# A change to a kernel

A Trainium2 kernel in raw Bass. Each change is traced through the code before it is run; then its result is given, and at the end why.

## The inputs

From the reference program:

~~~python
D_MODEL = 1024
BATCH = 1
SEQ = 1024
DEPTH = 2
MEM_LEN = 256
MIX_W = D_MODEL
GROUP_W = MIX_W // 4
N_FOX_HEADS = 4
N_SB_HEADS = 4
N_MLA_HEADS = 4
N_MEM_HEADS = 4
HEAD_DIM = GROUP_W // 4
MLA_Q_RANK = 256
MLA_KV_RANK = 128
MLA_NOPE = HEAD_DIM
MLA_ROPE = 32
MLA_V = GROUP_W // N_MLA_HEADS
ROPE_THETA = 10000.0
BLOCK_Q = 128
LN_EPS = 1e-5
RMS_EPS = 1e-6
FOX_FORGET_BIAS_INIT = 3.0
DEEPNORM_ALPHA = (2 * DEPTH) ** 0.25
DEEPNORM_BETA = (8 * DEPTH) ** -0.25
SPLIT_SIZES = (GROUP_W, GROUP_W, GROUP_W, N_FOX_HEADS,
               GROUP_W, GROUP_W, GROUP_W,
               MLA_Q_RANK, MLA_KV_RANK, MLA_ROPE,
               GROUP_W,
               MIX_W)
IN_COLS = sum(SPLIT_SIZES)
DEPTH_2 = 1
HEAD_DIM_2 = 64
ATTN_GROUPS = ((128, 1), (512, 4), (2048, 16))
ATTN_HEADS_PER_GROUP = 4
ATTN_HEADS = ATTN_HEADS_PER_GROUP * len(ATTN_GROUPS)
ATTN_WIDTH = ATTN_HEADS * HEAD_DIM_2
ATTN_OUT_WIDTH = ATTN_HEADS_PER_GROUP * HEAD_DIM_2
ATTN_BLOCK = 128
def setup_inputs(seed=0):
    out = dict(first_inputs(seed))
    for name, value in second_inputs(seed + 1).items():
        if name != "x":
            out[name + "_2"] = value
    return out
def setup_inputs(seed=0):
    import zlib
    import numpy as np
    out = dict(_drawn_inputs(seed))
    spreads = {}
    factors = {'mem': 3.482,
     'mem_ln_g': 8.0,
     'mem_ln_b': 8.0,
     'b_forget': 64.0,
     'mla_q_norm_g': 8.0,
     'w_mla_q_up': 3.08,
     'mla_kv_norm_g': 8.0,
     'w_mem_kv': 3.199,
     'norm_mix_post_2': 3.861,
     'norm_ffn_pre_2': 3.501,
     'norm_ffn_post_2': 4.11,
     'iclr_a0_2': 5.992,
     'k_k_2': 2.959,
     'k_a_2': 2.832,
     'gn_w_2': 3.976,
     'gn_b_2': 8.0}
    for name, (base, spread) in spreads.items():
        noise = np.random.default_rng([zlib.crc32(name.encode()), seed]).standard_normal(out[name].shape)
        drawn = base * np.exp(spread * noise) if base else spread * noise
        out[name] = __import__('jax').numpy.asarray(drawn.astype(out[name].dtype))
    for name, factor in factors.items():
        out[name] = (out[name] * factor).astype(out[name].dtype)
    return out
~~~

## The kernel

This version passes the check below. Parts that the changes do not touch are left out, as marked.

~~~python
from contextlib import ExitStack
import numpy as np
import concourse.bass as bass
from concourse import mybir
F32 = mybir.dt.float32
F32R = mybir.dt.float32r
I32 = mybir.dt.int32
ALU = mybir.AluOpType
ACT = mybir.ActivationFunctionType
AX = mybir.AxisListType
P = 128
D = 1024
S = 1024
KT = D // P
NT = S // P
# ... lines 16 to 24 left out
class Stage:
    def __init__(self, k, name):
# ... lines 27 to 29 left out
        self.before = k.stages[-1].sems if k.stages else []
        k.stages.append(self)
    def sem(self, what):
        s = self.scope.enter_context(self.k.nc.semaphore(f"{self.name}_{what}"))
        self.sems.append(s)
        return s
# ... lines 36 to 41 left out
def loop_edge(k, weights=()):
# ... lines 43 to 49 left out
    while k.stages:
# ... lines 51 to 54 left out
        self.psum = ctx.enter_context(nc.psum_tensor("banks", [P, 8, HALF], F32))
        self.stages = []
        ctx.enter_context(nc.allow_non_contiguous_dma(reason="vectors of gains are laid on the partitions"))
    def sem(self, name):
        return self.ctx.enter_context(self.nc.semaphore(name))
# ... lines 60 to 63 left out
    def over(self, name, shape, at, dt=F32R):
        return self.nc.alloc_sbuf_tensor_at(name, shape, dt, offset=at)
    def twofold(self, name, shape, ctx):
        at = self.next_place()
        value = self.sb(f"{name}_value", shape, ctx=ctx)
        return value, self.over(f"{name}_low", shape, at)
    def bank(self, b, n=HALF, p0=0, p1=P):
# ... lines 71 to 80 left out
        mm = nc.tensor.matmul(out, lhs, rhs, start=(i == 0), stop=(i == len(pairs) - 1))
# ... lines 82 to 101 left out
class SplitWeights:
    def __init__(self, k, high, two, prefix, sources, slots, ctx, more=None):
        self.more = more or {}
        self.k, self.high, self.two, self.src, self.slots = k, high, two, sources, slots
        self.loaded = [ctx.enter_context(k.nc.semaphore(f"{prefix}_loaded_{c}")) for c in range(len(sources))]
    def load(self, eng, c):
        eng.dma_start(self.two[self.slots[c]][0][:, :, 0:self.src[c].shape[-1]], self.src[c]).then_inc(self.loaded[c], 16)
        for at, src in self.more.get(c, ()):
# ... lines 110 to 116 left out
    def split(self, pool, chunks, rounded, done, used=None, first=0):
        nc = self.k.nc
        for n, c in enumerate(chunks):
# ... lines 120 to 130 left out
            last.then_inc(done, 1)
# ... lines 132 to 134 left out
def split_gemm(nc, out, pairs, first=True, last=True):
# ... lines 136 to 141 left out
def split_transpose_stage(k, name, src, high, low, scale=None, shift=None, store=None, prefetch=(), splits=(), w=None):
    value, low = low
    nc = k.nc
    st = Stage(k, name)
# ... lines 146 to 148 left out
    with nc.Block() as block:
        @block.sync
        def _(sp):
            st.clear_previous(sp)
            for c in prefetch:
# ... lines 154 to 168 left out
        def _(act):
            for g in range(2 * KT):
                c = g // 2
                act.wait_ge(turned, g + 1)
                if scale is None:
# ... lines 174 to 191 left out
class Condition:
    def __init__(self, k, a, number, weights, sums, rows):
        self.k, self.number, self.weights, self.sums = k, number, weights, sums
        self.bias = [rows[:, 256 * i:256 * (i + 1)] for i in range(2)]
        self.gain = [rows[:, 512 + 256 * i:768 + 256 * i] for i in range(2)]
# ... lines 197 to 201 left out
        part, at = divmod(self.column(j), D)
# ... lines 203 to 205 left out
        part, at = divmod(self.column(j), D)
        if part in POST_PART:
            return self.k.post_home[POST_PART[part]:POST_PART[part] + 1, at:at + 256]
        row = 8 * MOD_SLOT[part] + at // P
# ... lines 210 to 216 left out
    def loaded_rows(self, j):
        return 16 * sum(2 if self.gain_source(i) is not None else 1 for i in range(j % 2, j + 1, 2))
# ... lines 219 to 221 left out
        at = self.column(j)
        sp.dma_start(self.weights[j % 2], self.ada[:, :, at:at + 256]).then_inc(self.weights_here[j % 2], 16)
    def load_rows(self, sp, j):
        if j >= 2:
            sp.wait_ge(self.rows_away[j % 2], 16 * (j // 2))
        at = self.column(j)
        sp.dma_start(self.bias[j % 2], self.ada_b[0:1, at:at + 256]).then_inc(self.rows_here[j % 2], 16)
        gain = self.gain_source(j)
        if gain is not None:
# ... lines 231 to 294 left out
def project_stage(k, name, groups, w=None, loads=(), prefetch=(), tail=None, nbanks=8, first=0, tail_act=None,
# ... lines 296 to 299 left out
    st = Stage(k, name)
# ... lines 301 to 306 left out
    for g, (c, shape, pairs, who, _) in enumerate(groups):
        last_of[c] = g
        order[who].append(g)
    def region(g):
        p0, p1, n = groups[g][1]
        return k.psum[p0:p1, first + g % nbanks, 0:n]
    with nc.Block() as block:
        @block.sync
        def _(sp):
# ... lines 316 to 332 left out
            for c in prefetch:
# ... lines 334 to 341 left out
        def _(pe):
            seen = set()
            for g, (c, shape, pairs, who, _) in enumerate(groups):
                if c is not None and c not in seen:
# ... lines 346 to 350 left out
                if g >= nbanks:
                    former = groups[g - nbanks][3]
# ... lines 353 to 357 left out
            if quiet:
                g = len(groups) - nbanks
                pe.wait_ge(evac[groups[g][3]], order[groups[g][3]].index(g) + 1)
                hold_clock(k, k.psum[:, first + g % nbanks, 0:P], quiet)
        @block.vector
        def _(dve):
# ... lines 364 to 369 left out
            for i, g in enumerate(order["dve"]):
# ... lines 371 to 373 left out
                groups[g][4](region(g)).then_inc(evac["dve"], 1)
# ... lines 375 to 379 left out
        def _(act):
            if lead_act:
                lead_act(act)
            for i, g in enumerate(order["act"]):
# ... lines 384 to 386 left out
                groups[g][4](region(g)).then_inc(evac["act"], 1)
# ... lines 388 to 401 left out
def moving(nc, who, dst, scale=None):
    if scale is None:
# ... lines 404 to 407 left out
def transpose_stage(k, name, src, dst, channel_tiles, scale=None, shift=None, prefetch=(), w=None):
    nc = k.nc
    st = Stage(k, name)
# ... lines 411 to 413 left out
    with nc.Block() as block:
        @block.sync
        def _(sp):
            st.clear_previous(sp)
            for c in prefetch:
# ... lines 419 to 430 left out
        def _(dve):
            for g in range(1, n, 2):
# ... lines 433 to 435 left out
                if scale is None:
                    nc.vector.tensor_copy(out, k.bank(g % 8)).then_inc(evac["dve"], 1)
                else:
                    nc.vector.tensor_scalar(out, k.bank(g % 8), scale[:, c:c + 1],
                                            shift[:, c:c + 1] if shift is not None else 0.0,
                                            ALU.mult, ALU.add).then_inc(evac["dve"], 1)
        @block.scalar
        def _(act):
            for g in range(0, n, 2):
# ... lines 445 to 447 left out
                if scale is None:
                    nc.scalar.copy(out, k.bank(g % 8)).then_inc(evac["act"], 1)
                else:
                    nc.scalar.activation(out, k.bank(g % 8), ACT.Identity, scale=scale[:, c:c + 1],
                                         bias=shift[:, c:c + 1] if shift is not None else 0.0).then_inc(evac["act"], 1)
def stick_units():
    columns = {(p, half): [(p, half, b) for b in range(4 * half + 4)] for p in range(2) for half in range(2)}
# ... lines 455 to 457 left out
def stick_attention(k, name, qt, kt, values, out, z_bufs, sp_bufs, p_bufs, keep_bufs, w=None, splits=(), late=(), late_load=None):
    nc = k.nc
    st = Stage(k, name)
# ... lines 461 to 464 left out
    units = stick_units()
    N = len(units)
    first = [max(0, P * b - HALF * half) for p, half, b in units]
    diagonal = [b >= 4 * half for p, half, b in units]
    n_diagonal = [sum(diagonal[:u + 1]) for u in range(N)]
    half_rows = (slice(0, 64), slice(64, P))
    values_done, values_moved = st.sem("value_products_done"), st.sem("values_moved")
    faded_before = [sum(1 for x in units[:u + 1] if x[2]) for u in range(N)]
    def z(u):
        return logs(u)
    def logs(u, c0=None, c1=HALF):
        return k.psum[:, 2 * (u % 3):2 * (u % 3) + 2, first[u] if c0 is None else c0:c1]
    def part(bufs, u, c0=None, c1=HALF):
        return bufs[u % len(bufs)].rearrange("p (e n) -> p e n", e=2)[:, :, first[u] if c0 is None else c0:c1]
    def total(u):
        p, half, b = units[u]
        return out(p)[:, half * HALF + first[u]:(half + 1) * HALF]
    with nc.Block() as block:
# ... lines 483 to 488 left out
        def _(pe):
            def do_scores(u):
                if u >= 3:
                    pe.wait_ge(weights_ready, u - 2)
                p, half, b = units[u]
# ... lines 494 to 511 left out
            def do_sum(u):
                p, half, b = units[u]
# ... lines 514 to 537 left out
        def _(act):
# ... lines 539 to 549 left out
            def exponent(u):
                act.wait_ge(tails, u + 1)
                if diagonal[u]:
# ... lines 553 to 569 left out
        def _(dve):
            def softplus(u):
# ... lines 572 to 576 left out
                if diagonal[u]:
# ... lines 578 to 587 left out
            def add(u):
                acc = total(u)
                if units[u][2]:
# ... lines 591 to 604 left out
            for it in range(N + 2):
                if it == 0:
                    value_moves(0)
                if it < N:
                    softplus(it)
                if it == 1:
                    value_moves(2)
                if it >= 2:
                    add(it - 2)
                if it < N and diagonal[it]:
# ... lines 615 to 632 stand in the diff
    blocks = [sum(n for _, n in rows) for _, rows in units]
    pieces = [-(-2 * n // 4) for n in blocks]
    before = [sum(pieces[:u]) for u in range(N + 1)]
    first_col = [2 * sum(len(rows) for _, rows in units[:u]) for u in range(N)]
    half = (slice(0, 64), slice(64, P))
    low, total, inverse = k.rowmax, k.negmax, k.inverse_sum
    def rows_at(u):
        at, found = 0, []
        for i, (t, n) in enumerate(units[u][1]):
# ... lines 642 to 647 stand in the diff
    def slot(e, at, n):
        return k.psum[:, 2 * e:2 * e + 2, :].rearrange("p b n -> p (b n)")[:, at * P:(at + n) * P]
    def cols(buf, u, e, at, n):
        at += e * blocks[u]
        return buf[u % 2][:, at * P:(at + n) * P]
    with nc.Block() as block:
        @block.sync
        def _(sp):
            st.clear_previous(sp)
            if late and prefetch:
                sp.wait_ge(late_done, len(late))
            for c in prefetch:
# ... lines 660 to 665 stand in the diff
            def do_ahead(i):
                chunk, pairs, n, move = ahead[i]
                if i >= 4:
                    pe.wait_ge(ahead_moved, i - 3)
                    pe.wait_ge(w.loaded[chunk], 16)
                gemm(nc, k.bank(4 + i % 4, n), pairs).then_inc(ahead_done, 1)
            def do_scores(u):
# ... lines 673 to 695 stand in the diff
                    c = before[u] + j
                    if j == 0:
                        pe.wait_ge(scaled, 2 * u + 1)
                    if 4 * j + 4 > blocks[u]:
                        pe.wait_ge(scaled, 2 * u + 2)
                    if c >= 2:
                        pe.wait_ge(moved, c - 1)
                    for i in range(4 * j, min(4 * j + 4, n)):
                        mm = nc.tensor.transpose(k.psum[:, 4 + c % 2, i % 4 * P:(i % 4 + 1) * P],
                                                 weights[u % 2][:, i * P:(i + 1) * P], k.ident)
                    mm.then_inc(turned, 1)
            def do_sum(u):
                p = units[u][0]
# ... lines 709 to 713 left out
                for i, t, at, n in rows_at(u):
# ... lines 715 to 719 left out
            for it in range(N + 2):
                if it < N:
                    do_scores(it)
                if it == 0:
                    if late_weights is not None:
# ... lines 725 to 728 left out
                    for i in range(len(ahead)):
                        do_ahead(i)
                if it == 1 and ahead:
                    pe.wait_ge(ahead_moved, len(ahead))
# ... lines 733 to 745 left out
        def _(dve):
            step = Chain(st, dve, "dve_step")
            def row_max(u):
                p = units[u][0]
                for e in range(2):
                    dve.wait_ge(scores_done, 2 * u + e + 1)
                    if diagonal is not None:
                        for i, t, at, n in rows_at(u):
                            s = slot(e, at + n - 1, 1)
                            last = nc.vector.tensor_tensor(s, s, diagonal, ALU.add)
                        last.then_inc(masked, 1)
                        dve.wait_ge(masked, 2 * u + e + 1)
                    if bias is not None and u == p * len(pair_units):
                        dve.wait_ge(bias_here[2 * p + e], 16)
                    for i, t, at, n in rows_at(u):
                        s = slot(e, at, n)
                        if bias is not None:
# ... lines 763 to 767 left out
            def scale(u):
                for e in range(2):
                    dve.wait_ge(exp_done, 2 * u + e + 1)
                    n_rows = len(units[u][1])
                    step(nc.vector.reciprocal(column(inverse, u, e, 0, n_rows), column(total, u, e, 0, n_rows)))
                    for i, t, at, n in rows_at(u):
# ... lines 774 to 776 left out
            def out_move(u):
                p = units[u][0]
                dve.wait_ge(summed, u + 1)
                for i, t, at, n in rows_at(u):
# ... lines 781 to 789 left out
        def _(act):
            nc.scalar.preload_act_table_set("natural_log_exp_and_others")
            def exponent(u, e):
# ... lines 793 to 795 left out
                for i, t, at, n in rows_at(u):
                    last = nc.scalar.activation(cols(weights, u, e, at, n), slot(e, at, n), ACT.Exp, scale=-1.0,
# ... lines 798 to 806 left out
            for it in range(N + 1):
# ... lines 808 to 813 left out
                if it == 0:
# ... lines 815 to 817 left out
                    for i, (chunk, pairs, n, move_ahead) in enumerate(ahead):
                        act.wait_ge(ahead_done, i + 1)
                        move_ahead(k.bank(4 + i % 4, n)).then_inc(ahead_moved, 1)
# ... lines 821 to 824 left out
    half = 16
# ... lines 826 to 836 left out
    q, key = np.arange(P)[:, None], np.arange(P)[None, :]
# ... lines 838 to 843 left out
HEAD_SCALE = 0.125
# ... lines 845 to 847 left out
def common_tensors(k):
# ... lines 849 to 856 left out
    k.causal_add = k.consts[:, P:2 * P]
# ... lines 858 to 860 left out
    k.one = k.sb("one", [P, 1])
# ... lines 862 to 874 left out
    k.sb("before_blocks", [P, 8])
    k.two_base = k.next_place()
CHUNKS = range(20)
(C_FL, C_FQ, C_FK, C_FV, C_SQ, C_SK, C_SV, C_CQ, C_CKV, C_MQ, C_MK, C_MV, C_GATE, _, _, _, C_OUT, _, _, _) = CHUNKS
SLOT_OF = {C_FL: 4, C_FQ: 0, C_FK: 1, C_FV: 3, C_MQ: 0, C_MK: 1, C_MV: 5, C_OUT + 2: 2, C_OUT + 3: 3}
FORGET_COLS = 32
class Holder:
    pass
def first_block(k, a):
    nc = k.nc
# ... lines 885 to 893 stand in the diff
        one_mixed = k.over("first_mixed", [P, KT, S], k.x_at, F32)
        h_high = k.over("h_high", [P, KT, S], k.ht_at)
        two_at = k.next_place()
        two_value, two_low = k.twofold("second", [P, KT, S], own)
        two_mixed = k.over("second_mixed", [P, KT, S], two_at, F32)
        heads_at = k.next_place()
        qt = k.sb("queries", [P, 4, S], ctx=own)
        kt = k.sb("keys", [P, 4, S], ctx=own)
        mixed_high = k.over("mixed_high", [P, KT, S], heads_at)
        low_t = k.over("latents_channel_major", [P, 3, S], low_t_at, F32)
# ... lines 904 to 908 left out
        k.cum_home = nc.dram_tensor("forget_sums_waiting", (4, S), F32, kind="Internal").ap()
        small = k.sb("small_columns", [P, 16], ctx=own)
        def over_slot(i, high_at, two_at):
            shape = [P, KT, 256]
            w_high.append(k.over(f"weights_high_{i}", shape, high_at))
            w_two.append((k.over(f"weights_value_{i}", shape, two_at, F32), k.over(f"weights_low_{i}", shape, two_at)))
        over_slot(2, values_at, scratch_at)
        over_slot(3, scratch_at + 2 * S * 4, scratch_at + 4 * S * 4)
        forget_at = k.next_place()
        w_high.append(k.sb("weights_forget_high", [P, KT, FORGET_COLS], F32R, ctx=own))
# ... lines 919 to 931 stand in the diff
                return a[name][n].rearrange("(kt p) c -> p kt c", p=P)[:, :, c0:c1]
            def columns(name, start, count, rows=rows):
                return [rows(name, start + 256 * i, start + 256 * (i + 1)) for i in range(count)]
            b.W = SplitWeights(k, w_high, w_two, f"layer_{n}_w",
                               [rows("w_in", O_FL, O_FL + FORGET_COLS)] + columns("w_in", O_FQ, 3) + columns("w_in", O_SQ, 3)
                               + columns("w_in", O_CQ, 1) + [rows("w_in", O_CKV, O_KR + 32)] + columns("w_in", O_MQ, 1)
                               + columns("w_mem_kv", 0, 2) + columns("w_in", O_GATE, 4) + columns("w_out", 0, 4),
                               [SLOT_OF[c] if c in SLOT_OF else c % 2 for c in CHUNKS], k.ctx,
                               {C_CKV: [(160 + 32 * i, rows("w_in", O_KR, O_KR + 32)) for i in range(3)]})
            layers.append(b)
# ... lines 942 to 947 left out
def over_tokens(b, c, col, width, half):
    s = slice(half * HALF, (half + 1) * HALF)
    return [(b.W.parts(c, i, col, col + width), (b.h_high[:, i, s], b.h_low[:, i, s])) for i in range(KT)]
def over_columns(b, c, t, col, width, high=None, low=None):
    tok = slice(t * P, (t + 1) * P)
    high, low = (b.h_high, b.h_low) if high is None else (high, low)
    return [((high[:, i, tok], low[:, i, tok]), b.W.parts(c, i, col, col + width)) for i in range(KT)]
def vector_rows(a, rows):
    mu = a["shift_mu_2"][0].rearrange("(r c) -> r c", c=P)
    loads, at = [], 0
    for name in ("norm_mix_pre_2", "norm_ffn_pre_2", None, "decay_w0_2", "iclr_a0_2", "k_k_2", "k_a_2", "r_k_2", "gn_w_2", "gn_b_2"):
        if name is None:
            loads.append((rows[at:at + 24, :], mu[0:24, :]))
# ... lines 961 to 963 left out
        loads.append((rows[at:at + 8, :], src))
        at += 8
    loads.append((rows[96:98, :], mu[24:26, :]))
    return loads
def boundary(k, a, last, b):
    nc = k.nc
    st = Stage(k, f"edge_{b.number if b else DEPTH}")
# ... lines 971 to 991 left out
    if b:
        W = b.W
        for half in range(2):
            fox.append(("logit", half))
# ... lines 996 to 1005 left out
    mem = b is not None and last is None
# ... lines 1007 to 1022 left out
    def bank(g, n=HALF):
# ... lines 1024 to 1027 left out
        half, c, i = g // 16, g // 4 % 4, g % 4
# ... lines 1029 to 1040 left out
    with nc.Block() as block:
        @block.sync
        def _(sp):
            st.clear_previous(sp)
            if last:
# ... lines 1046 to 1049 left out
                if not b:
# ... lines 1051 to 1053 left out
                    for half in range(2):
# ... lines 1055 to 1059 left out
                        tiles = slice(4 * half, 4 * half + 4)
# ... lines 1061 to 1201 left out
        def _(dve):
# ... lines 1203 to 1217 left out
            def moments(half):
                tiles = slice(4 * half, 4 * half + 4)
# ... lines 1220 to 1223 left out
            def invert_root(half):
                tiles = slice(4 * half, 4 * half + 4)
# ... lines 1226 to 1233 left out
            def low(half, c):
                n = 8 * half + c
                s = slice(half * HALF, (half + 1) * HALF)
# ... lines 1237 to 1288 left out
            def mean_square(first, end):
                tiles = slice(first, end)
# ... lines 1291 to 1387 left out
        def _(act):
            def root(half):
                tiles = slice(4 * half, 4 * half + 4)
# ... lines 1391 to 1481 left out
def first_layer(k, a, b):
    nc = k.nc
    mixed, qt, kt, W = b.mixed, b.qt, b.kt, b.W
# ... lines 1485 to 1493 left out
    def paired(dst, c, first_tile, scale=None, engines=("act", "dve")):
        out = []
        for tile in range(2):
            for half in range(2):
                who = engines[half]
                out.append((c, (0, P, HALF), over_tokens(b, c, first_tile * P + tile * P, P, half), who,
# ... lines 1500 to 1507 left out
    pair_attention(k, "fox" + tag, (weight_bufs, turned_bufs), half_of(qt), half_keys(kt), own, pair_tile(0), CAUSAL_UNITS,
                   diagonal=k.causal_add, bias=mixed[:, 2:6, :], bias_here=b.forget_here, splits=(C_SQ, C_SK), w=W,
# ... lines 1510 to 1513 left out
    groups = paired(qt, C_SQ, 0, HEAD_SCALE, ("act", "act")) + paired(kt, C_SK, 0, None, ("act", "act"))
    for t in range(NT - 4):
        groups.append((C_SV, (0, P, 256), over_columns(b, C_SV, t, 0, 256), "act", moving(nc, "act", values[:, t, :])))
    project_stage(k, "sb_project" + tag, groups, W, loads=(C_SV,), splits=(C_SV,), prefetch=(C_CQ,),
# ... lines 1518 to 1524 left out
    def turned_part(p, e):
        h = 2 * p + e
        return slice(32 * h, 32 * h + 32), qt[:, 2, :], kt[:, 2, :]
    mem_queries = (qt[:, 3, :], kt[:, 3, :])
    def mem_query(tile, half):
        rows = mem_queries[tile][:, half * HALF:(half + 1) * HALF]
        return C_MQ, over_tokens(b, C_MQ, tile * P, P, half), HALF, moving(nc, "act", rows, -HEAD_SCALE)
    def mem_key(tile):
        pairs = [(W.value(C_MK)[:, i, tile * P:(tile + 1) * P], b.memt[:, i, :]) for i in range(KT)]
# ... lines 1534 to 1540 stand in the diff
    pair_attention(k, "mem" + tag, (weight_bufs, mem_turned_bufs), mem_half, half_keys(b.mem_keys), own, pair_tile(3), MEM_UNITS,
                   prefetch=(C_GATE + 1,), splits=(C_GATE, C_GATE + 1), w=W, late=mem_values, late_weights=C_MV, quiet=(0, 10))
    gate_stage(k, b, tag)
def low_rank_stages(k, a, b, tag, rider):
    nc, W, layer = k.nc, b.W, b.number
    qt, kt = b.qt, b.kt
    values = b.values
    low = kt[:].rearrange("p a s -> p (a s)")[:, 0:NT * RANKS].rearrange("p (t r) -> p t r", t=NT)
    with ExitStack() as own:
        low_t = b.low_t
# ... lines 1551 to 1555 left out
        sums = b.small[:, 0:16].rearrange("p (t two) -> p t two", two=2)
# ... lines 1557 to 1559 left out
        def lead_sp(sp):
# ... lines 1561 to 1563 left out
            for i in range(2):
                loads.append((up_q[:, i, 0:256].rearrange("p (h c) -> p h c", h=4), q_up[:, i, :, 0:64]))
                loads.append((up_q[:, i, 256:384].rearrange("p (h c) -> p h c", h=4), q_up[:, i, :, 64:96]))
                loads.append((up_kv[:, 256 * i:256 * i + 256].rearrange("p (h c) -> p h c", h=4), kv_up[:, :, 64 * i:64 * i + 64]))
# ... lines 1568 to 1573 left out
        groups = []
        for t in range(NT):
# ... lines 1576 to 1578 left out
            groups.append((C_CQ, (0, P, 256), over_columns(b, C_CQ, t, 0, 256), "act", keep))
        for t in range(NT):
# ... lines 1581 to 1583 left out
            groups.append((C_CKV, (0, P, P), over_columns(b, C_CKV, t, 0, P), "act", keep_kv))
        for half in range(2):
            groups.append((C_CKV, (0, P, HALF), over_tokens(b, C_CKV, P, P, half),
# ... lines 1587 to 1603 left out
        project_stage(k, "latent_project" + tag, groups, W, lead_sp=lead_sp, then_wait=[(arrived, 160)], nbanks=7, rider=rider,
# ... lines 1605 to 1609 left out
    st = Stage(k, "latent_heads" + tag)
# ... lines 1611 to 1715 left out
def gate_stage(k, b, tag):
    nc, W = k.nc, b.W
    mixed = b.mixed
    st = Stage(k, "gate" + tag)
# ... lines 1720 to 1722 left out
    with nc.Block() as block:
        @block.sync
        def _(sp):
# ... lines 1726 to 1728 left out
            for n in range(4):
                sp.wait_ge(products, 4 * (n + 1))
                W.load(sp, C_GATE + 2 + n)
        @block.tensor
        def _(pe):
            for g in range(n_groups):
# ... lines 1735 to 1739 left out
                gemm(nc, k.bank(g % 4), over_tokens(b, C_GATE + c, g // 2 % 2 * P, P, g % 2)).then_inc(products, 1)
            hold_clock(k, k.psum[:, 4, 0:P], 12)
        @block.gpsimd
        def _(pool):
            def used(c):
                if c < C_OUT + 2:
                    pool.wait_ge(products, 4 * (c - 2 - C_GATE + 1))
            W.split(pool, (C_OUT + 2, C_OUT + 3, C_GATE + 2, C_GATE + 3, C_OUT), rounded, split, used)
# ... lines 1748 to 1788 left out
    q, key = np.arange(P)[:, None], np.arange(P)[None, :]
# ... lines 1790 to 1793 left out
def constants_two():
# ... lines 1795 to 1799 left out
    for m in LEVELS:
        below = (a // (2 * m) == b // (2 * m)) & ((a // m) % 2 == 1) & ((b // m) % 2 == 0)
        cols.append(below | (a == b) if m > 1 else below)
# ... lines 1803 to 1808 left out
        self.sem, self.eng, self.n = st.sem(name), eng, 0
# ... lines 1810 to 1815 left out
    st = Stage(k, name)
# ... lines 1817 to 1907 left out
def window_attention(k, qk, vt, weights, turned_buf, parts, masks, oat, clear, w_in, early, late):
    nc = k.nc
    st = Stage(k, "window")
# ... lines 1911 to 1916 left out
    units = [(p, g, run) for p in range(2) for g in range(3) for run in range(2)]
    N = len(units)
    rows_of = [window_rows(g, run) for p, g, run in units]
    blocks = [sum(len(keys) for _, _, keys in r) for r in rows_of]
    pieces = [2 * n // 4 + (1 if 2 * n % 4 else 0) for n in blocks]
    before = [sum(pieces[:u]) for u in range(N + 1)]
    low, total, logs = (k.sb(f"window_{n}", [P, N, 2, 4], ctx=k.window_scope) for n in ("row_min", "row_sum", "row_log"))
    inverse = k.sb("window_row_inverse", [P, 2, 4], ctx=k.window_scope)
    half = (slice(0, 64), slice(64, P))
    outs = [parts[0:3], parts[6:8] + parts[2:3]]
    lses = [parts[3:6], parts[8:10] + parts[5:6]]
    def slot(e, at, n):
        return k.psum[:, 2 * e:2 * e + 2, :].rearrange("p b n -> p (b n)")[:, at * P:(at + n) * P]
# ... lines 1930 to 1936 left out
    with nc.Block() as block:
# ... lines 1938 to 1956 left out
        def _(pe):
            def do_scores(u):
                p, g, run = units[u]
                if u:
                    pe.wait_ge(exp_done, 2 * u)
                for i, (tile, at, keys) in enumerate(rows_of[u]):
                    for e in range(2):
                        mm = nc.tensor.matmul(slot(e, at, len(keys)), by_group(qk[half[e], query_tile(g, p), :], g, tile),
# ... lines 1965 to 1981 left out
            def do_sum(u):
                p, g, run = units[u]
# ... lines 1984 to 2027 left out
        def _(dve):
            step = Chain(st, dve, "dve_step")
            def row_max(u):
                p, g, run = units[u]
                for e in range(2):
                    dve.wait_ge(scores_done, 2 * u + e + 1)
                    for i, (tile, at, keys) in enumerate(rows_of[u]):
                        s = slot(e, at, len(keys))
# ... lines 2036 to 2047 left out
            def out_move(u):
                p, g, run = units[u]
# ... lines 2050 to 2091 left out
        def _(act):
            nc.scalar.preload_act_table_set("natural_log_exp_and_others")
            def exponent(u, e):
# ... lines 2095 to 2097 left out
                for i, (tile, at, keys) in enumerate(rows_of[u]):
                    last = nc.scalar.activation(cols(weights, u, e, at, len(keys)), slot(e, at, len(keys)), ACT.Exp, scale=-1.0,
# ... lines 2100 to 2111 left out
            def lse_move(u):
                p, g, run = units[u]
# ... lines 2114 to 2157 left out
class PairWeights:
# ... lines 2159 to 2170 left out
    def split(self, pool, n):
        s = n % 2
        pool.wait_ge(self.here[s], 16 * (n // 2 + 1))
        parts = [slice(i, i + 2) for i in range(0, KT, 2)]
# ... lines 2175 to 2181 left out
    def products(self, k, n, half):
        t = slice(half * HALF, (half + 1) * HALF)
# ... lines 2184 to 2196 left out
    two = [(k.over(f"window_weights_value_{i}", shape, at + 16 * kb * i + 8 * kb, F32),
            k.over(f"window_weights_low_{i}", shape, at + 16 * kb * i + 8 * kb)) for i in range(2)]
    columns = [256 * c for c in range(W_LOW)] + [O_LOW] + [256 * (W_LOW + g) for g in VALUE_ORDER]
    k.window_w = SplitWeights(k, high, two, "window_w", [w_in[:, :, c:c + 256] for c in columns],
                              [c % 2 for c in range(len(columns))], k.ctx)
def windows(k, a, w_in, mod, oat, scope):
# ... lines 2203 to 2215 left out
    more = k.sb("window_parts", [P, 2, S], ctx=scope)
# ... lines 2217 to 2220 left out
    W = k.window_w
# ... lines 2222 to 2229 left out
    parts.append(TWO_PI - sum(parts))
# ... lines 2231 to 2260 left out
    st = Stage(k, "window_project")
# ... lines 2262 to 2272 left out
    with nc.Block() as block:
# ... lines 2274 to 2304 left out
        def _(pe):
# ... lines 2306 to 2339 left out
            def values(n):
                group, t = divmod(n, NT)
                c, g = W_LOW + 1 + group, n_values + n
# ... lines 2343 to 2345 left out
                tok = slice(t * P, (t + 1) * P)
# ... lines 2347 to 2359 left out
        def _(act):
# ... lines 2361 to 2381 left out
            for n in range(WINDOW_GROUPS * NT - LATE_VALUES):
                group, t = divmod(n, NT)
                g = n_values + n
                act.wait_ge(products, g + 1)
                nc.scalar.copy(vt[:, VALUE_ORDER[group], t, :], k.bank(g % 4, 256)).then_inc(moved, 1)
# ... lines 2387 to 2439 left out
def rwkv_front_banks(groups):
    first = {j: 2 + 2 * i for i, j in enumerate(J_ORDER)}
    return [first[kind] + half if p == 0 and kind in first else (kind in J_ORDER and half) or (kind == "low_a") * 1
            for kind, half, p, _ in groups]
# ... lines 2444 to 2473 left out
class Turns:
    def __init__(self, places):
        self.at = {key: n for n, (*key, _) in enumerate(places) for key in [tuple(key)]}
        self.engine = [engine for *_, engine in places]
        self.count = {}
        seen = {"act": 0, "dve": 0}
        for n, engine in enumerate(self.engine):
# ... lines 2481 to 2484 left out
def rwkv(k, a, w_in, vec, oat, gates, scope):
# ... lines 2486 to 2527 left out
    st = Stage(k, "pairs")
# ... lines 2529 to 2535 left out
        st.sem(n) for n in ("kept", "growth_ready", "decay_ready", "key_norm_ready",
                            "state_ready", "y_root_ready"))
    lx_ready, inv_ready, cum_ready, t_ready, bonus_in, k_ready, key_scaled, a_ready, b_ready, ends_ready = (
        st.sem(n) for n in ("l_and_identity_ready", "first_inverse_ready", "logs_ready", "iclr_term_ready", "bonus_products_ready", "k_ready",
                            "key_scaled", "a_ready", "b_ready", "ends_ready"))
# ... lines 2541 to 2543 left out
        st.sem(n) for n in ("front_sums_rounded", "front_sums_split", "out_sums_rounded", "out_sums_split"))
# ... lines 2545 to 2550 left out
        n, bank = front_at(*key)
# ... lines 2552 to 2564 left out
    rows = (slice(0, 64), slice(64, 128))
# ... lines 2566 to 2576 left out
    with nc.Block() as block:
# ... lines 2578 to 2624 left out
        def _(pe):
# ... lines 2626 to 2638 left out
            def low_rank(p, half):
                s = slice(half * HALF, (half + 1) * HALF)
                if half == 0:
                    pe.wait_ge(low_here[p % 2], 32 * (p // 2 + 1))
                for r, kind in zip(rows, ("low_w", "low_a")):
# ... lines 2644 to 2656 left out
            def first_gates():
                pe.wait_ge(gates.split_done, 1)
                for g, (i, half) in enumerate(EARLY_GATES):
# ... lines 2660 to 2663 left out
                    t = slice(half * HALF, (half + 1) * HALF)
# ... lines 2665 to 2670 left out
            def by_head_ones(key, p, high, low):
                b = back_bank(key, p)
                for half in range(2):
                    s = slice(half * HALF, (half + 1) * HALF)
# ... lines 2675 to 2682 left out
            def wide(key, p, part, lhs, rhs, of_heads, to_heads):
                b = back_bank(key, p)
                for n, h in order[16 * part:16 * part + 16]:
                    src, dst = (h, n % 2) if of_heads else (n % 2, h)
                    o = n // 2 % 4 * P
                    mm = nc.tensor.matmul(k.psum[rows[dst], b + src, o:o + P], lhs(rows[src], n, h), rhs(rows[src], n, h),
                                          start=True, stop=True)
                mm.then_inc(back_done, 1)
            def crossed(key, p, lhs, rhs, of_heads):
                b = back_bank(key, p)
                for n, h in order:
                    src, dst = (h, n % 2) if of_heads else (n % 2, h)
                    o = n // 2 * CHUNK
                    mm = nc.tensor.matmul(k.psum[rows[dst], b + src, o:o + CHUNK], lhs(rows[src], n, h), rhs(rows[src], n, h),
                                          start=True, stop=True)
                mm.then_inc(back_done, 1)
            def straight(key, p, lhs, rhs):
                b = back_bank(key, p)
                for n in range(NCH):
                    for h in range(2):
                        mm = nc.tensor.matmul(k.psum[rows[h], b + n // 8, n % 8 * CHUNK:(n % 8 + 1) * CHUNK],
                                              lhs(rows[h], n, h), rhs(rows[h], n, h), start=True, stop=True)
# ... lines 2705 to 2709 left out
            def slot(x, q0, q1=None):
                if q1 is None:
                    return lambda r, n, h: x[r, at(n, h), q0, :]
                return lambda r, n, h: x[r, at(n, h), q0:q1, :].rearrange("p q c -> p (q c)")
# ... lines 2714 to 2733 left out
            def accumulate(b, n, pairs, first, last):
                for h, r, lhs, rhs in pairs:
                    mm = nc.tensor.matmul(k.psum[rows[h], b + n % 2, n // 2 * CHUNK:(n // 2 + 1) * CHUNK], lhs, rhs,
                                          start=first, stop=last, skip_group_check=True)
                return mm
            def by_token(n, lhs, rhs):
                r = rows[n % 2]
                return [(h, r, lhs(r, n, h), rhs(r, n, h)) for h in range(2)]
            def by_channel(n, lhs, rhs):
                return [(h, rows[h], lhs(rows[h], n, h), rhs(rows[h], n, h)) for h in range(2)]
            def pair(p, fill, fill_last):
# ... lines 2745 to 2768 left out
                for lev in range(1, 6):
# ... lines 2770 to 2774 left out
                    crossed(f"z{lev}", p, slot(lbx, 0), cut_at(inv), False)
                    if lev == 1:
                        wait_freed(pe, "lk1", p)
                        wait_freed(pe, "v_tok", p)
                        crossed("lkv", p, slot(lk, 0), cut_at(v_tok), False)
# ... lines 2780 to 2802 left out
                for i in range(2):
                    wait_freed(pe, f"wu{i}", p)
                    wide(f"gr{i}", p, i, slot(wu, 0), slot(lbx, 1, 3), False, True)
# ... lines 2806 to 2811 left out
                for n in range(NCH - 1):
                    mm = accumulate(sums, n, by_token(n, slot(lbx, 2), slot(wu, 1)), False, n == 0)
                mm.then_inc(state_done, 1)
                ys = back_bank("y", p)
                for n in range(NCH):
                    accumulate(ys, n, by_token(n, cut_at(v_tok), slot(lk, 1)), n < 2, False)
                for n in range(NCH):
                    mm = accumulate(ys, n, by_token(n, slot(wu, 1), slot(lbx, 1)), False, n == 0)
# ... lines 2820 to 2869 left out
        def _(dve):
# ... lines 2871 to 2880 left out
            def add_identity(x, p, done):
                nc.vector.tensor_tensor(x, x, k.eye64.unsqueeze(1).broadcast_to([P, NCH, CHUNK]), ALU.add).then_inc(done, 1)
# ... lines 2883 to 2905 left out
            def logs(p):
                front_freed(dve, "low_w", 1, p)
                for n in range(NCH):
                    s = slice(n * CHUNK, (n + 1) * CHUNK)
# ... lines 2910 to 2958 left out
            for it in range(-1, PAIRS + 1):
# ... lines 2960 to 3003 left out
                if is_back:
# ... lines 3005 to 3007 left out
                    for i in range(2):
                        b = wait_back(dve, f"gr{i}", p)
                        part = slice(8 * i, 8 * i + 8)
# ... lines 3011 to 3057 left out
        def _(act):
            step = Chain(st, act, "act_step")
            nc.scalar.copy(ones[:], k.head_ones).then_inc(front_rounded, 1)
            def move(key, p, dst, src=None):
                b = wait_back(act, key, p)
                nc.scalar.copy(dst, k.banks2(b) if src is None else src(b)).then_inc(back_free["act"], 1)
# ... lines 3064 to 3210 left out
class Gates:
    def __init__(self, k, w_in, oat_at, wr_at, merged_at):
# ... lines 3213 to 3226 left out
        places = (values[0], highs[0], values[1], oat_at)
        self.out = [k.over(f"mix_out_weights_{i}", [P, KT // 2, HALF], at, F32) for i, at in enumerate(places)]
        self.out_low = [k.over(f"mix_out_weights_low_{i}", [P, KT // 2, HALF], at) for i, at in enumerate(places)]
# ... lines 3230 to 3233 left out
    def slot(self, c):
        return 2 if c == 1 else c % 2
    def load(self, sp, c):
        for i, at in enumerate((O_GA, O_GR)):
            sp.dma_start(self.value[self.slot(c)][:, :, i, :], self.w_in[:, :, at + c * P:at + (c + 1) * P]).then_inc(self.here[c % 2], 16)
    def split(self, pool, c):
        nc, s = self.k.nc, self.slot(c)
# ... lines 3241 to 3248 left out
    def split_branch(self, pool, c, rounded, done):
        nc, s = self.k.nc, c % 2
        value = self.branch[s][:, 2:10, :]
        parts = [slice(i, i + 2) for i in range(0, KT, 2)]
# ... lines 3253 to 3258 left out
        last.then_inc(done, 1)
# ... lines 3260 to 3267 left out
def branches(k, a, post, post_at, oat, merged, gates, w_out):
    nc = k.nc
    wbr = a["w_branch_2"][0].rearrange("(kt p) c -> p kt c", p=P)
    st = Stage(k, "branches")
# ... lines 3272 to 3280 left out
    units = [(0, 0), (1, 0), (0, 1), (1, 1)] + [(c, half) for c in range(2, KT) for half in range(2)]
# ... lines 3282 to 3284 left out
    def done_with(c):
        return max(m for m, (chunk, _) in enumerate(units) if chunk == c) + 1
    with nc.Block() as block:
# ... lines 3288 to 3333 left out
        def _(pe):
            def gate(n):
# ... lines 3336 to 3342 left out
                for i in range(2):
                    mm = gemm(nc, k.bank(2 * (n % 4) + i), [((gates.high[gates.slot(c)][:, j, i, :], gates.low[gates.slot(c)][:, j, i, :]),
# ... lines 3345 to 3352 left out
            def of_attention(m):
                c, half = units[m]
# ... lines 3355 to 3358 left out
            def of_rwkv(m):
                c, half = units[m]
# ... lines 3361 to 3392 left out
        def _(act):
# ... lines 3394 to 3418 left out
            for m, (c, half) in enumerate(units[:-LATE_SPLITS]):
# ... lines 3420 to 3422 left out
        def _(dve):
# ... lines 3424 to 3428 left out
            for m, (c, half) in enumerate(units):
# ... lines 3430 to 3436 left out
                if 1 <= m <= len(units) - LATE_SPLITS:
                    dve.wait_ge(merged_rounded, m)
                    gates.subtract_rows(nc.vector, merged, *units[m - 1])
UP_ORDER = [(0, 0), (1, 0), (0, 1), (1, 1)] + [(tile, half) for tile in range(2, KT) for half in range(2)]
class FeedForward:
    def __init__(self, k, a, oat_at, ort_at, wr_at, merged_at):
# ... lines 3443 to 3449 left out
        self.w_high = [k.over(f"ffn_weights_high_{i}", [P, 4 * HALF], at) for i, at in enumerate((oat_at, wr_at))]
        places = (beyond, wr_at + 8 * kb)
        self.w_value = [k.over(f"ffn_weights_value_{i}", [P, 4 * HALF], at, F32) for i, at in enumerate(places)]
        self.w_low = [k.over(f"ffn_weights_low_{i}", [P, 4 * HALF], at) for i, at in enumerate(places)]
# ... lines 3454 to 3467 left out
    def weights(self, c, i, c0, c1):
        w = 256 if c < 4 else HALF
        return [part[:, i * w + c0:i * w + c1] for part in (self.w_high[c % 2], self.w_low[c % 2])]
    def up_product(self, g, i):
        tile, half = UP_ORDER[g]
        s = slice(half * HALF, (half + 1) * HALF)
        return self.weights(tile // 2, i, tile % 2 * P, tile % 2 * P + P), (self.h_high[:, i, s], self.h_low[:, i, s])
    def begin_up(self, g):
        split_gemm(self.k.nc, self.k.bank(g), [self.up_product(g, i) for i in range(KT - 1)], last=False)
    def split_chunk(self, pool, c, rounded, split, count):
        nc = self.k.nc
        high, value, low = self.w_high[c % 2], self.w_value[c % 2], self.w_low[c % 2]
        parts = [slice(i * 256, i * 256 + 256) for i in range(KT)]
# ... lines 3481 to 3487 left out
def mix_out(k, ffn, merged, gates, mod, post):
    nc = k.nc
    st = Stage(k, "mix_out")
# ... lines 3491 to 3511 left out
    with nc.Block() as block:
        @block.sync
        def _(sp):
            st.clear_previous(sp)
            ffn.load(sp, 0, 0)
            for half in range(2):
                sp.wait_ge(x_ready, 4 * half + 4)
                tiles = slice(4 * half, 4 * half + 4)
# ... lines 3520 to 3661 left out
def feed_forward(k, ffn, post, out):
# ... lines 3663 to 3666 left out
    w_high, loaded, weights, back = ffn.w_high, ffn.loaded, ffn.weights, ffn.back
    def ffn_part(part, which):
        first, last = which == "first", which == "last"
        st = Stage(k, f"ffn_part_{part}")
# ... lines 3671 to 3840 left out
~~~

## The check

Each version is built for the chip and then run in the instruction-level simulator with its race detector on. The run must end, and the outputs must be finite and agree with the reference within bounds. A version can fail by a data race, a semaphore race, a deadlock, NaN or inf, wrong values, a read of memory that it has not written, or a refusal by the build. The simulator fills memory that was never written with NaN and refuses most reads of bytes that still belong to an earlier tile.

## Change 1, to the kernel above

~~~diff
--- before.py
+++ after.py
@@ -615,18 +615,19 @@
                     mask_diagonal(it)
 CAUSAL_UNITS = (((7, 8),), ((6, 7),), ((5, 6), (1, 2)), ((4, 5), (0, 1)), ((3, 4), (2, 3)))
 MEM_UNITS = tuple(tuple((t, 2) for t in range(4 * i, 4 * i + 4)) for i in range(2))
+SWAPPED_FROM = 2
 def late_place(k, i):
     return k.psum[:, 6 + i // 2, i % 2 * 256:(i % 2 + 1) * 256]
 def pair_attention(k, name, bufs, q, key, value, out, pair_units, diagonal=None, bias=None, bias_here=(),
                    prefetch=(), w=None, splits=(), turned_part=None, late=(), late_weights=None, quiet=(0, 0),
-                   ahead=(), then_load=None):
+                   ahead=(), then_load=None, swapped=None):
     nc = k.nc
     st = Stage(k, name)
     names = ("scores_done", "masked", "max_ready", "exp_done", "scaled", "turned", "act_moved", "summed", "out_moved",
              "late_values_done", "late_values_moved")
     (scores_done, masked, max_ready, exp_done, scaled, turned, moved, summed, out_moved,
      late_done, late_moved) = (st.sem(n) for n in names)
-    ahead_done, ahead_moved = st.sem("ahead_done"), st.sem("ahead_moved")
+    ahead_done, ahead_moved, swapped_here = st.sem("ahead_done"), st.sem("ahead_moved"), st.sem("swapped_rows_here")
     weights, turned_buf = bufs
     units = [(p, rows) for p in range(2) for rows in pair_units]
     N = len(units)
@@ -642,6 +643,23 @@
             found.append((i, t, at, n))
             at += n
         return found
+    def pieces_of(u):
+        found = []
+        for i, t, at, n in rows_at(u):
+            done = 0
+            while done < n:
+                size = min(n - done, 4 - (at + done) % 4)
+                found.append((at + done, t, done, size))
+                done += size
+        return found
+    def by_banks(found, u):
+        groups = []
+        for piece in found:
+            if groups and u >= SWAPPED_FROM and len(groups[-1]) == 1 and groups[-1][0][0] // 4 != piece[0] // 4:
+                groups[-1].append(piece)
+            else:
+                groups.append([piece])
+        return groups
     def column(x, u, e, i, n=1):
         c = first_col[u] + e * len(units[u][1]) + i
         return x[:, c:c + n]
@@ -660,6 +678,10 @@
                 w.load(sp, c)
             if ahead:
                 sp.wait_ge(ahead_done, len(ahead))
+                for rows in half:
+                    other = half[1] if rows is half[0] else half[0]
+                    sp.dma_start(swapped[rows, :], turned_part(0, 0)[1][other, :]).then_inc(swapped_here, 16)
+                sp.wait_ge(swapped_here, 32)
                 w.load(sp, then_load)
         @block.tensor
         def _(pe):
@@ -673,23 +695,33 @@
                 p = units[u][0]
                 if u:
                     pe.wait_ge(exp_done, 2 * u)
-                for i, t, at, n in rows_at(u):
-                    done = 0
-                    while done < n:
-                        size = min(n - done, 4 - (at + done) % 4)
+                found = pieces_of(u)
+                if turned_part is None:
+                    for at, t, done, size in found:
                         for e in range(2):
-                            mm = nc.tensor.matmul(slot(e, at + done, size), q(p, e, t), key(p, e, done * P, (done + size) * P),
-                                                  start=True, stop=turned_part is None)
-                            if turned_part is None and i == len(units[u][1]) - 1 and done + size == n:
+                            mm = nc.tensor.matmul(slot(e, at, size), q(p, e, t), key(p, e, done * P, (done + size) * P),
+                                                  start=True, stop=True)
+                            if at == found[-1][0]:
                                 mm.then_inc(scores_done, 1)
-                        for e in range(2 if turned_part else 0):
+                    return
+                if u == SWAPPED_FROM:
+                    pe.wait_ge(swapped_here, 32)
+                for group in by_banks(found, u):
+                    for at, t, done, size in group:
+                        for e in range(2):
+                            nc.tensor.matmul(slot(e, at, size), q(p, e, t), key(p, e, done * P, (done + size) * P),
+                                             start=True, stop=False)
+                    for at, t, done, size in group:
+                        for e in range(2):
                             rows, q_turned, key_turned = turned_part(p, e)
-                            mm = nc.tensor.matmul(slot(e, at + done, size), q_turned[rows, t * P:(t + 1) * P],
+                            if at >= 4 and u >= SWAPPED_FROM:
+                                first = (rows.start + 64) % P
+                                rows, q_turned = slice(first, first + 32), swapped
+                            mm = nc.tensor.matmul(slot(e, at, size), q_turned[rows, t * P:(t + 1) * P],
                                                   key_turned[rows, done * P:(done + size) * P], start=False, stop=True,
                                                   tile_position=(rows.start, 0))
-                            if i == len(units[u][1]) - 1 and done + size == n:
+                            if at == found[-1][0]:
                                 mm.then_inc(scores_done, 1)
-                        done += size
             def do_turn(u):
                 n = 2 * blocks[u]
                 for j in range(pieces[u]):
@@ -885,9 +917,10 @@
     with ExitStack() as own:
         k.sb("before_mem", [P, 8], ctx=own)
         memt = k.sb("mem_channel_major", [P, KT, MEM], ctx=own)
-        w_high, w_two = [], []
+        w_high, w_two, places = [], [], []
         for i in range(2):
             low_t_at = k.next_place()
+            places.append(low_t_at)
             w_high.append(k.sb(f"weights_high_{i}", [P, KT, 256], F32R, ctx=own))
             w_two.append(k.twofold(f"weights_{i}", [P, KT, 256], own))
         one_value, one_low = k.x, k.over("first_low", [P, KT, S], k.x_at)
@@ -919,13 +952,14 @@
         w_two.append(k.twofold("weights_forget", [P, KT, FORGET_COLS], own))
         over_slot(5, low_t_at, low_t_at)
         mem_keys = k.over("mem_keys", [P, 2, MEM], forget_at, F32)
+        swapped_rows = k.over("rotary_rows_swapped", [P, S], places[0], F32)
         gate_sigmoids = k.over("gate_sigmoids", [P, KT, S], heads_at, F32)
         layers = []
         for n in range(DEPTH):
             b = Holder()
             b.number, b.memt, b.qt, b.kt, b.values, b.scratch, b.small, b.low_t = n, memt, qt, kt, values, scratch, small, low_t
             b.h_high, b.mixed_high, b.gate_sigmoids = h_high, mixed_high, gate_sigmoids
-            b.mem_keys = mem_keys
+            b.mem_keys, b.swapped_rows = mem_keys, swapped_rows
             b.x, b.mixed, b.mixed_low = (one_value, one_mixed, one_low) if n == 0 else (two_value, two_mixed, two_low)
             b.after, b.h_low = (two_value, two_low) if n == 0 else (one_value, one_low)
             def rows(name, c0, c1, n=n):
@@ -1534,7 +1568,8 @@
         return C_MK, pairs, MEM, moving(nc, "act", b.mem_keys[:, tile, :])
     ahead = [mem_query(tile, half) for tile in range(2) for half in range(2)] + [mem_key(tile) for tile in range(2)]
     pair_attention(k, "mla" + tag, (weight_bufs, turned_bufs), half_of(qt), half_keys(kt), own, pair_tile(2), CAUSAL_UNITS,
-                   diagonal=k.causal_add, prefetch=(C_MK, C_MV), w=W, turned_part=turned_part, ahead=ahead, then_load=C_GATE)
+                   diagonal=k.causal_add, prefetch=(C_MK, C_MV), w=W, turned_part=turned_part, ahead=ahead, then_load=C_GATE,
+                   swapped=b.swapped_rows)
     def mem_half(p, e, t):
         return mem_queries[p][64 * e:64 * e + 64, t * P:(t + 1) * P]
     mem_values = [([(b.memt[:, i, t * P:(t + 1) * P], W.value(C_MV)[:, i, :]) for i in range(KT)], values[:, t, :]) for t in range(2)]
~~~

### Trace

1. The hunks in order.
 - `SWAPPED_FROM = 2`, a parameter `swapped=None`, and one more semaphore, `swapped_here`, per `pair_attention` stage.
 - `pieces_of(u)` lists `(at, t, done, size)`; `by_banks` pairs neighbouring pieces in different PSUM banks for `u >= 2`.
 - SP, after `ahead_done`: two SBUF-to-SBUF DMAs into `swapped`, a wait for 32, then `w.load(sp, then_load)`.
 - `do_scores` is rewritten, with PE waiting `swapped_here` at `u == 2`.
 - `first_block` keeps `places`, and lays `swapped_rows` `[P, S]` F32 at `places[0]`.
 - The Holder and the "mla" call pass it on.

2. Pieces, run by hand. The old loop cut with `4 - (at + done) % 4`, and the new one does the same.
 - u=0, `((7, 8),)`: (0,7,0,4), (4,7,4,4).
 - u=2, `((5, 6), (1, 2))`: (0,5,0,4), (4,5,4,2), (6,1,0,2).
 - u=3: (0,4,0,4), (4,4,4,1), (5,0,0,1).
 - u=4: (0,3,0,4), (4,2,0,3).
 - u=9, the last, repeats u=4 with p=1.
 The increment test changed to `at == found[-1][0]`. Starts are distinct, so only the last piece matches, once per e: two increments per unit. This equals the old `i == len(units[u][1]) - 1 and done + size == n`, and DVE's `2 * u + e + 1` still counts right. Stages without `turned_part` keep piece order, e order and `stop=True`, then return.

3. Does pairing open two accumulation groups in one bank? For u=2 the groups are [(0),(4)] and [(6)]. Slot e=0 is banks 0 and 1; e=1 is banks 2 and 3. The first group's four opening matmuls have `start=True` in banks 0, 2, 1, 3, each once, and four `start=False` matmuls follow. The condition `groups[-1][0][0] // 4 != piece[0] // 4` forbids a same-bank pair. Piece (6) clears the bits of banks 1 and 3 only after (4) has received its second product; its own columns are disjoint, and the data of (4) stays because only bits are cleared. For u=0 and 1 groups are single, the old order. No partial sum is overwritten.

4. Row tiles in one bank. The Trainium skill warns that different row tiles must not write one bank at the same time. For p=0, u=2, assuming the halves `half_of` and `half_keys` name, the order is: m0A (rows 0–63, bank 0), m1A (64–127, bank 2), m0B (0–63, bank 1), m1B (64–127, bank 3), then t0A (row 0, bank 0), t1A (row 32, bank 2), t0B (row 64, bank 1), t1B (row 96, bank 3). The four small products hit four distinct banks.
 Can t0B meet m0B in bank 1? m1B, issued after m0B with the same width, occupies rows 64–127 and stands between them. t1A and m1A share bank 2, with m0B on rows 0–63 between them. Neither of these is a wait.
 Piece (6) then sends m0C on rows 0–63 into bank 1. t0B is 256 columns on rows 64–95; m0C queues behind t0A and t1A, 512 columns each on its own rows. The mirrored case, p=1, u=7: m1C (rows 64–127, bank 3) queues behind the 512-column t0A and t1A, while t1B on row 32 is 256 columns.
 The version before had a closer pair, m1 and then t1 at p=0: bank 2, rows 64–127 and 32–63, two instructions apart. The new sequence spaces such pairs further.

5. Does `scores_done` for e=0 still cover everything DVE reads? The increment sits on t0 of the last piece. The skill states that matmuls start and complete in program order, so all e=0 writes have landed. What remains then is t1 in bank 3 (e=1), while DVE reads banks 0 and 1. No bank is shared.

6. Which values does the swapped operand hold? SP writes `swapped[0:64]` from `qt[64:128, 2, :]` and `swapped[64:128]` from `qt[0:64, 2, :]`. For p=0, e=1, rows.start=32: `first` = 96, and `swapped[96:128]` = `qt[32:64]`, head 1's rows. For p=1, e=0: start 64, first 0, `swapped[0:32]` = `qt[64:96]`. Queries are right.
 Keys now come from the swapped rows of `kt[:, 2, :]`. Are they equal? The weights' `more` entry loads `O_KR` at 160, 192 and 224 beside the columns 128 to 160, so four copies of the one rotary key project to 128 partitions by `over_tokens(b, C_CKV, P, P, half)`. The rotation is among lines left out, but each head needs the same rotated key there, so the copies agree.
 `tile_position=(rows.start, 0)` reads the reassigned `rows`, matching both operands' start partition.

7. Who else owns `places[0]`? It is taken before `weights_high_0`, 8 KiB per partition; `swapped_rows` needs 1024·4 = 4096 bytes. `low_t_at` ends the loop as slot 1's place, so `low_t` and slot 5 are elsewhere. In "mla", slot 0's high part holds C_MQ, read by the `mem_query` products in `ahead`. SP waits `ahead_done` for `len(ahead)` = 4 + 2 = 6, incremented by each gemm, before overwriting. C_MK's slot 1 and C_MV's slot 5 are elsewhere.
 `then_load` = C_GATE = 12, slot 0, fills `two[0]`, not high; its split into high comes in the "mem" stage, `splits=(C_GATE, C_GATE + 1)`. "mla" has `splits=()`.
 Could `weight_bufs` or `turned_bufs` lie there, their definitions being left out? "fox" uses the same buffers while splitting C_SQ (4, slot 0) into that high part, so they are apart.

8. Are the reads ordered? The two DMAs add 16 each, and PE and SP wait only for the full 32, so no partial count is acted on. Every byte of `[P, S]` is written before PE's first swapped read at u=2; later units follow on the same queue. `qt[:, 2, :]` is only read in this stage: `ahead` moves go to `qt[:, 3, :]`, `kt[:, 3, :]` and `mem_keys`.

9. Deadlock? PE reaches u=2 after issuing all `ahead` gemms at `it == 0`; SP needs only those. Nothing SP waits for lies behind PE's new wait. `swapped_here` is a stage semaphore, with both its waits inside the stage, for `st.clear_previous` to clear.

10. Legality. A DMA between partitions of SBUF in matching F32 has no compute-engine rule against it. Row starts 0, 32, 64, 96 with K=32 are permitted. The overlay adds no SBUF. One semaphore more per attention stage is small; the live total cannot be formed from the printed lines.

11. Weighing. No step ended in a fault. The riskiest new access is the overwrite of `weights_high_0` by the swap DMAs, closed by `sp.wait_ge(ahead_done, len(ahead))` and, for the reader, `pe.wait_ge(swapped_here, 32)`. The residue is the simulator's treatment of row tiles and the omitted rotation. The forecast is that the version passes.

Verdict before the run: it passes the check (chance of passing: 86 in 100).

### Result

The version passed the check. It also gave the right result on a Trainium2 chip.

## Why change 1 passed

A near version failed with a data race:

~~~text
PsumBankConflict: PSUM bank conflict (core 0): PE WRITE(banks) and the earlier PE WRITE(banks) both use PSUM bank 1, partitions 0-31, and nothing orders them: the earlier instruction is PE instruction #2083 and engine PE is only synchronized with PE instructions through #2068. PSUM collision: two Tensor Engine matmuls from different row tiles (stationary operands at SBUF partitions 64 and 0, tiling mode 32x128) write the same PSUM bank quadrant (partitions 0-127 and 0-127) without ordering. The PE array runs different row tiles of one tiling mode concurrently; on trn2 this is NRT error 1004 (PSUM_COLLISION) at 4 or more fp32 columns per matmul and silently wrong sums at 1-2 columns.
[cut]
~~~

From that version to this one:

~~~diff
--- before.py
+++ after.py
@@ -712,8 +712,8 @@
                             nc.tensor.matmul(slot(e, at, size), q(p, e, t), key(p, e, done * P, (done + size) * P),
                                              start=True, stop=False)
-                    for j, (at, t, done, size) in enumerate(group):
+                    for at, t, done, size in group:
                         for e in range(2):
                             rows, q_turned, key_turned = turned_part(p, e)
-                            if j:
+                            if at >= 4 and u >= SWAPPED_FROM:
                                 first = (rows.start + 64) % P
                                 rows, q_turned = slice(first, first + 32), swapped
~~~

The easiest place to break is a bank that receives small products from two pieces. In "mla", unit 2 groups its pieces as [(0), (4)] and [(6)], and pieces (4) and (6) both write bank 1 for head 0. In this version `if at >= 4 and u >= SWAPPED_FROM:` chooses the row tile by bank. At p=0 both pieces' small products for e=0 then start at partition 64, the same row tile; piece (0) in bank 0 keeps partition 0.

The near version tested `if j:`, the place within the group. Piece (4), second in its group, was swapped to partition 64. Piece (6), alone in its group, had j = 0 and stayed at partition 0. The message names exactly that: PE writes to bank 1, stationary operands at partitions 64 and 0, mode 32x128, with nothing ordering them. The pair is likely these two of unit 2; unit 3, with pieces (4) and (5), has the same shape.

The rule that different row tiles may not write one bank at the same time comes from the Trainium skill on PSUM; that page's own measurement and the message both speak of row tiles of one tiling mode. Bank 1 does change row tile from unit 1 to unit 2, and where p changes, but there `pe.wait_ge(exp_done, 2 * u)` stands between.

The trace in hindsight. The forecast was right, but the deciding pair was not tested. Step 4 came nearest: it checked t0B against m0B and m0C, whose row tiles belong to another tiling mode, and never the small product of (4) against that of (6) in bank 1.

Step 4 is false in "The new sequence spaces such pairs further". With the halves it assumes, at unit 2 t0B (row 64) and m0C (rows 0–63) are two instructions apart in bank 1, and so are m0C and t0C (row 64): the same two as before.

Steps 4, 6 and 7 leaned on left-out lines: the halves, the rotation of the keys, and the place of the attention buffers. The passing run settles the key copies and the overlay as far as the check and that chip run reach.

To carry over. When matmuls on small row tiles are regrouped or moved to other partitions, list for each PSUM bank every row tile of that tiling mode that writes it between two waits that cover the matmuls before them (as `exp_done` does here, and a wait for operands alone may not), across groups as well as within one.
